# A change to a kernel

A Trainium2 kernel in Tile for eight cores. Each change is traced through the code before it is run; then its result is given, and at the end why.

## The inputs

From the reference program:

~~~python
D_MODEL = 1024
BATCH = 1
SEQ = 1024
DEPTH = 1
HEAD_DIM = 64
N_Q_HEADS = 8
N_KV_HEADS = 2
Q_PER_KV = N_Q_HEADS // N_KV_HEADS
ATTN_WIDTH = N_Q_HEADS * HEAD_DIM
KV_WIDTH = N_KV_HEADS * HEAD_DIM
WINDOW = 128
ATTN_BLOCK = WINDOW
CONV_WIDTH = D_MODEL // 2
CONV_KERNEL = 31
MIX_WIDTH = ATTN_WIDTH + CONV_WIDTH
IN_WIDTH = ATTN_WIDTH + 2 * KV_WIDTH + 2 * CONV_WIDTH
N_EXPERTS = 32
TOP_K = 4
D_EXPERT = D_MODEL
SWIGLU_LIMIT = 7.0
SWIGLU_ALPHA = 1.702
EXPERT_BLOCK = 128
RMS_EPS = 1e-5
LN_EPS = 1e-5
kernel_name = "hymba_conformer_swa_sink_moe"
_drawn_inputs = setup_float32
def setup_float32(seed: int = 0) -> dict:
    key = jax.random.key(0)
    ks = jax.random.split(key, 24)
    f32 = jnp.float32
    def nrm(k, shape, scale):
        return jax.random.normal(k, shape, f32) * scale
    L = DEPTH
    return {
        "x": nrm(ks[0], (BATCH, SEQ, D_MODEL), 1.0),
        "g_mix": 1.0 + nrm(ks[1], (L, D_MODEL), 0.02),
        "w_in": nrm(ks[2], (L, D_MODEL, IN_WIDTH), D_MODEL ** -0.5),
        "b_in": nrm(ks[3], (L, IN_WIDTH), 0.02),
        "sinks": nrm(ks[4], (L, N_Q_HEADS), 0.5),
        "w_dw": nrm(ks[5], (L, CONV_KERNEL, CONV_WIDTH), CONV_KERNEL ** -0.5),
        "b_dw": nrm(ks[6], (L, CONV_WIDTH), 0.02),
        "ln_g": 1.0 + nrm(ks[7], (L, CONV_WIDTH), 0.02),
        "ln_b": nrm(ks[8], (L, CONV_WIDTH), 0.02),
        "g_attn_out": 1.0 + nrm(ks[9], (L, ATTN_WIDTH), 0.02),
        "g_conv_out": 1.0 + nrm(ks[10], (L, CONV_WIDTH), 0.02),
        "w_out": nrm(ks[11], (L, MIX_WIDTH, D_MODEL), MIX_WIDTH ** -0.5),
        "b_out": nrm(ks[12], (L, D_MODEL), 0.02),
        "g_ffn": 1.0 + nrm(ks[13], (L, D_MODEL), 0.02),
        "w_router": nrm(ks[14], (L, D_MODEL, N_EXPERTS), D_MODEL ** -0.5),
        "b_router": nrm(ks[15], (L, N_EXPERTS), 0.01),
        "w1": nrm(ks[16], (L, N_EXPERTS, D_MODEL, 2 * D_EXPERT), D_MODEL ** -0.5),
        "b1": nrm(ks[17], (L, N_EXPERTS, 2 * D_EXPERT), 0.02),
        "w2": nrm(ks[18], (L, N_EXPERTS, D_EXPERT, D_MODEL), D_EXPERT ** -0.5),
        "b2": nrm(ks[19], (L, N_EXPERTS, D_MODEL), 0.02),
        "g_final": 1.0 + nrm(ks[20], (D_MODEL,), 0.02),
    }
def setup_float32(seed=0):
    import zlib
    import numpy as np
    out = dict(_drawn_inputs(seed))
    spreads = {}
    factors = {'sinks': 4.76, 'b_router': 2.713, 'b1': 6.849, 'b2': 7.955, 'g_final': 2.95}
    for name, (base, spread) in spreads.items():
        noise = np.random.default_rng([zlib.crc32(name.encode()), seed]).standard_normal(out[name].shape)
        drawn = base * np.exp(spread * noise) if base else spread * noise
        out[name] = __import__('jax').numpy.asarray(drawn.astype(out[name].dtype))
    for name, factor in factors.items():
        out[name] = (out[name] * factor).astype(out[name].dtype)
    return out
def setup_inputs():
    return {k: jnp.asarray(v).astype(jnp.bfloat16) for k, v in setup_float32(0).items()}
~~~

## The kernel

This version passes the check below. Parts that the changes do not touch are left out, as marked.

~~~python
# ... lines 1 to 6 stand in the diff
ALU = mybir.AluOpType
AX = mybir.AxisListType
SH = ("core_a", "core_b", "hbm")
# ... lines 10 to 15 stand in the diff
        "b1": (None, SH, None),
        "w2": (None, SH, None, None),
    }
def kernel(tc, ins, outs):
    nc = tc.nc
    V, S, T, P = nc.vector, nc.scalar, nc.tensor, nc.gpsimd
# ... lines 22 to 28 stand in the diff
    mk = np.zeros((8, 128, 272), np.float32)
    mk[:, :, :128] = np.where(ii[None, :] > ii[:, None], 0.0, NEG)[None]
    mk[:, :, 128:256] = np.where(ii[None, :] <= ii[:, None], 0.0, NEG)[None]
    mk[0, :, :128] = NEG
    mk[1:, :, 256] = 1.0
    mask_t = nc.inline_tensor(mk.reshape(1024, 272).astype(bfnp), name="mask_t")
    tid_t = nc.inline_tensor((ii[:, None] + 128 * np.arange(8)[None, :]).astype(np.float32), name="tid_t")
    pid = nc.sync.partition_id()
    from contextlib import ExitStack
    with ExitStack() as stk:
        keep = stk.enter_context(tc.tile_pool(name="keep", bufs=1))
        dpool = stk.enter_context(tc.tile_pool(name="dram", bufs=1, space=DRAM))
        wpool = stk.enter_context(tc.tile_pool(name="wp", bufs=1))
        h_all = dpool.tile([1024, 1024], bf, name="h_all")
        part = [dpool.tile([1152, 512], bf, name=f"part{i}") for i in range(2)]
        identf = keep.tile([128, 161], f32, name="identf")
        mhalf = keep.tile([128, 1], f32, name="mhalf")
        ident = keep.tile([128, 128], bf, name="ident")
        x_mid = keep.tile([128, 1024], f32, name="x_mid")
        gfinB = keep.tile([128, 1024], bf, name="gfinB")
        b1T = keep.tile([128, 2, 32], f32, name="b1T")
        b2s = keep.tile([32, 1024], bf, name="b2s")
        GT = keep.tile([32, 128], f16, name="GT")
        cnt_i = keep.tile([128, 8], i32, name="cnt_i")
# ... lines 53 to 62 stand in the diff
            r = pool.tile([128, 1], f32, name="rs_r", tag="rs_r", bufs=8)
            P.tensor_tensor(r[:], v[:], mhalf[:], op=ALU.pow)
            if post != 1.0:
                V.tensor_scalar(r[:], r[:], post, None, op0=ALU.mult)
            return r
        def after(d, other, why):
            tc.add_manual_dep(d.ins, other.ins.name,
                              mybir.DependencyInfo(mybir.DependencyClass.Sync, mybir.DependencyReason.DATA), reason=why)
        wchunks = []
        prev = []
        extra = []
        gatekeeper = []
        def load_chunk():
# ... lines 76 to 82 stand in the diff
            if c < 4:
                src = ins["w1"][0, e].rearrange("(k p) f -> p k f", p=128)[:, :, c * 512:(c + 1) * 512]
            else:
                src = ins["w2"][0, e].rearrange("(k p) f -> p k f", p=128)[:, :, (c - 4) * 512:(c - 3) * 512]
            for h in range(2):
                d = nc.sync.dma_start(out=t[:, 4 * h:4 * h + 4, :], in_=src[:, 4 * h:4 * h + 4, :])
                if len(prev) >= 3:
                    after(d, prev[-3], "keep the DMA queue short")
                if gatekeeper:
                    after(d, gatekeeper[0], "let the routing exchange go first")
                prev.append(d)
            wchunks.append(t)
        with ExitStack() as sa:
            A = sa.enter_context(tc.tile_pool(name="A", bufs=1))
            psA = sa.enter_context(tc.tile_pool(name="psA", bufs=1, space=PSUM))
# ... lines 98 to 108 stand in the diff
            rows = A.tile([1, 4864], bf, name="rows")
            wr = A.tile([128, 8, 32], bf, name="wr")
            b1r = A.tile([32, 256], bf, name="b1r")
# ... lines 112 to 121 stand in the diff
            for nme, src in (("b_v", ins["b_in"][0:1, 640:768]), ("sinks", ins["sinks"][0:1, :]),
                             ("b_dw", ins["b_dw"][0:1, :]), ("ln_g", ins["ln_g"][0:1, :]), ("ln_b", ins["ln_b"][0:1, :]),
                             ("b_out", ins["b_out"][0:1, :]), ("g_ffn", ins["g_ffn"][0:1, :]),
                             ("b_router", ins["b_router"][0:1, :]), ("g_final", ins["g_final"][:].unsqueeze(0))):
                n = src.shape[1]
                offs[nme] = (o, o + n)
                rowsrc.append((rows[0:1, o:o + n], src))
                o += n
            P.dma_start(out=wd[:], in_=ins["w_dw"][0])
# ... lines 131 to 143 stand in the diff
                d = nc.sync.dma_start(out=w_in[:, :, a:b], in_=w_in_r[:, :, a:b])
# ... lines 145 to 159 stand in the diff
            uT = A.tile([128, 8, 256], f16, name="uT")
            vT = A.tile([128, 38], f32, name="vT")
            xs = {}
            V.tensor_copy(ident[:], id16)
            for ti, xt in ((1, xo), (0, xh)):
                sq = A.tile([128, 1024], bf, name="sq", tag="sq", bufs=1)
                ssq = A.tile([128, 1], f32, name="ssq", tag="ssq", bufs=2)
                S.activation(sq[:], xt[:], AF.Square, accum_out=ssq[:])
                r = rstd(A, ssq[:], 1024, 1e-5)
                u = A.tile([128, 1024], f16, name="u", tag="u", bufs=2)
                V.tensor_scalar(u[:], xt[:], r[:], None, op0=ALU.mult)
                xs[ti] = u
                if ti == 1:
                    vps = tr([128, 1024], bf, "vps")
                    T.transpose(vps[:, 0:38], vr[0:38, :], ident[0:38, 0:38])
                    V.tensor_copy(vT[:], vps[:, 0:38])
# ... lines 176 to 183 stand in the diff
            qT = A.tile([128, 4, 128], f16, name="qT")
            perm = A.tile([128, 128], f16, name="perm")
            V.tensor_copy(perm[:, 0:64], cbs[:, 64:128])
            V.tensor_copy(perm[:, 64:128], cbs[:, 0:64])
            skB = A.tile([128, 8], f32, name="skB")
            psk = mm([128, 512], "bc")
            T.matmul(psk[:, 0:8], lhsT=ones_bf[0:1, :], rhs=row("sinks"), start=True, stop=True)
            S.copy(skB[:].rearrange("p (g b a) -> p g a b", g=2, b=2), psk[:, 0:8].rearrange("p (g a b) -> p g a b", g=2, a=2))
            pk = mm([128, 256], "pk")
            for k in range(8):
                T.matmul(pk[:], lhsT=w_in[:, k, 512:640], rhs=uT[:, k, :], start=k == 0, stop=k == 7)
            V.tensor_scalar(kT[:], pk[:], vT[:, 12:13], None, op0=ALU.add)
            for ti in range(2):
                pv = mm([128, 128], "pv")
                T.matmul(pv[:], lhsT=ones_bf[0:1, :], rhs=row("b_v"), start=True, stop=False)
# ... lines 199 to 204 left out
            av_h = []
# ... lines 206 to 214 left out
            def att_scores(g):
                sc = psA.tile([128, 4, 256], f32, name="sc", tag="sc")
                for b in range(2):
                    T.matmul(sc[:, 2 * b:2 * b + 2, :], lhsT=ident[:], rhs=mask[:, 0:256].unsqueeze(1).to_broadcast([128, 2, 256]),
                             start=True, stop=False)
                    for a in range(2):
                        h = 4 * g + 2 * a + b
                        ks = kT if g == b else kTs
                        T.matmul(sc[:, 2 * b + a, :], lhsT=qT[64 * b:64 * b + 64, h // 2, :], rhs=ks[64 * b:64 * b + 64, :],
                                 start=False, stop=a == 1)
                gs = slice(4 * g, 4 * g + 4)
                mx = A.tile([128, 4], f32, name="mx", tag="mx", bufs=2)
                V.reduce_max(mx[:], sc[:], axis=AX.X)
                V.tensor_tensor(mx[:], mx[:], skB[:, gs], op=ALU.max)
                V.tensor_scalar(negm[:, gs], mx[:], -1.0, None, op0=ALU.mult)
                V.tensor_tensor(es[:, gs], skB[:, gs], mx[:], op=ALU.subtract)
                pr = A.tile([128, 4, 256], f16, name="pr", tag="pr", bufs=2)
                for j in range(4):
                    S.activation(pr[:, j, :], sc[:, j, :], AF.Exp, bias=negm[:, 4 * g + j:4 * g + j + 1],
                                 accum_out=den[:, 4 * g + j:4 * g + j + 1])
# ... lines 235 to 241 stand in the diff
                    for kt in range(2):
                        T.transpose(pt[:, 2 * j + kt, :], pr[:, j, kt * 128:(kt + 1) * 128], id16)
                pts = A.tile([128, 8, 128], f16, name="pts", tag="pts", bufs=2)
                V.tensor_copy(pts[:], pt[:])
                for j in range(4):
                    h = 4 * g + 2 * (j % 2) + j // 2
                    for kt in range(2):
                        T.matmul(av[:, h * 64:(h + 1) * 64], lhsT=pts[:, 2 * j + kt, :], rhs=vS[:, kt, 64 * g:64 * g + 64],
                                 start=kt == 0, stop=kt == 1)
            uc = A.tile([128, 4, 158], f16, name="uc")
            bgh = A.tile([128, 4], f32, name="bgh")
            V.tensor_scalar(bgh[:], vT[:, 18:22], 0.5, None, op0=ALU.mult)
            hmf = A.tile([128, 1], f32, name="hmf")
            V.tensor_copy(hmf[:], mask[:, 256:257])
            def conv_in(c):
                pa = mm([128, 158], "pa")
                pg = mm([128, 158], "pg")
                for k in range(8):
                    T.matmul(pa[:], lhsT=w_in[:, k, 768 + c * 128:896 + c * 128], rhs=uT[:, k, 98:256], start=k == 0, stop=k == 7)
                for k in range(8):
                    T.matmul(pg[:], lhsT=w_in[:, k, 1280 + c * 128:1408 + c * 128], rhs=uT[:, k, 98:256], start=k == 0, stop=k == 7)
                th = A.tile([128, 158], f32, name="th", tag="th", bufs=2)
                aa = A.tile([128, 158], f32, name="aa", tag="aa", bufs=2)
                S.activation(th[:], pg[:], AF.Tanh, bias=bgh[:, c:c + 1], scale=0.5)
# ... lines 266 to 286 stand in the diff
            for j in range(2, 4):
                q_proj(j)
            make_diag(0)
            conv_in(0)
            pr1 = att_scores(1)
            make_diag(1)
            conv_in(1)
            att_out(0, pr0)
            conv_taps(0)
# ... lines 296 to 298 left out
            S.activation(es[:], es[:], AF.Exp)
            V.tensor_tensor(den[:], den[:], es[:], op=ALU.add)
# ... lines 301 to 309 left out
            def branch_T(src, gcol, base):
                tp = tr([128, 8, 128], f16, "tpb")
# ... lines 312 to 315 left out
            def branch_rms(src, pre, post):
                sq = A.tile([128, 1024], bf, name="sq", tag="sq", bufs=1)
# ... lines 318 to 326 left out
            gffnB = A.tile([128, 1024], bf, name="gffnB")
            brB = A.tile([128, 32], f32, name="brB")
            xb = x_mid
            def bcast(dst, nme, a, b):
                p = mm([128, 512], "bc")
                T.matmul(p[:, 0:b - a], lhsT=ones_bf[0:1, :], rhs=row(nme, a, b), start=True, stop=True)
                S.copy(dst, p[:, 0:b - a])
            bcast(lngB[:], "ln_g", 0, 512)
            bcast(lnbB[:], "ln_b", 0, 512)
            for hf in range(2):
                sl = slice(hf * 512, (hf + 1) * 512)
                pb = mm([128, 512], "bc")
                T.matmul(pb[:], lhsT=ones_bf[0:1, :], rhs=row("b_out", hf * 512, hf * 512 + 512), start=True, stop=True)
                V.tensor_tensor(xb[:, sl], pb[:], xo[:, sl], op=ALU.add)
            for hf in range(2):
                bcast(gffnB[:, hf * 512:(hf + 1) * 512], "g_ffn", hf * 512, hf * 512 + 512)
            bcast(brB[:], "b_router", 0, 32)
            PA = psA.tile([128, 4, 256], f32, name="PA", tag="sc")
            for hf in range(2):
                for k in range(4):
# ... lines 347 to 359 stand in the diff
            S.activation(tz[:], z[:], AF.Tanh, scale=0.5)
            cn = A.tile([128, 512], f16, name="cn")
# ... lines 362 to 368 stand in the diff
                    T.matmul(po[:], lhsT=mixT[:, k, :], rhs=w_out[:, k, hf * 512:(hf + 1) * 512], start=k == 4, stop=k == 7)
                sl = slice(hf * 512, (hf + 1) * 512)
# ... lines 371 to 421 stand in the diff
            sl = mm([128, 36], "sl")
            T.matmul(sl[:], lhsT=upper, rhs=mb[:].rearrange("p r j -> p (r j)"), start=True, stop=False)
            for r in range(8):
                T.matmul(sl[:, (r + 1) * 4:36].rearrange("p (r j) -> p r j", j=4), lhsT=ones_bf[:],
                         rhs=mb[:, r:r + 1, :].to_broadcast([128, 8 - r, 4]), start=False, stop=r == 7)
            Vt = A.tile([128, 8, 4, 3], f16, name="Vt")
            V.memset(Vt[:, :, :, 2], 1.0)
            V.tensor_copy(Vt[:, :, :, 0], tid[:].unsqueeze(2).to_broadcast([128, 8, 4]))
            V.tensor_scalar(Vt[:, :, :, 1], Gr[:], 0.5, None, op0=ALU.mult)
            slf = A.tile([128, 32], f32, name="slf")
            V.scalar_tensor_tensor(slf[:], mb[:, 0:8, :].rearrange("p r j -> p (r j)"), -4096.0, sl[:, 0:32], op0=ALU.mult, op1=ALU.add)
# ... lines 433 to 441 stand in the diff
            for j in range(4):
                oh = []
                for r in range(8):
                    ohs = A.tile([128, 256], f16, name="ohs", tag="ohs", bufs=8)
                    V.tensor_scalar(ohs[:], iota, slf[:, r * 4 + j:r * 4 + j + 1], None, op0=ALU.is_equal)
                    oh.append(ohs)
                for m in range(2):
# ... lines 449 to 455 stand in the diff
            V.scalar_tensor_tensor(sidx[:], vld[:], identf[:, 160:161], tokf[:], op0=ALU.mult, op1=ALU.add)
            b1ps = tr([128, 1024], bf, "b1ps")
            for g in range(2):
                T.transpose(b1ps[:, g * 32:(g + 1) * 32], b1r[:, g::2], ident[0:32, 0:32])
            V.tensor_copy(b1T[:].rearrange("p a b -> p (a b)"), b1ps[:, 0:64])
            V.tensor_scalar(b1T[:, 1, :], b1T[:, 1, :], 1.0, None, op0=ALU.add)
            for hf in range(2):
                bcast(gfinB[:, hf * 512:(hf + 1) * 512], "g_final", hf * 512, hf * 512 + 512)
# ... lines 464 to 490 stand in the diff
                    n = eng.value_load(cnt_i[0:1, col + e:col + e + 1], min_val=1, max_val=hi)
                    reg = eng.shape_register(e + col)
# ... lines 493 to 501 stand in the diff
                for m in range(2):
                    P.indirect_dma_start(out=xg[(e % 2) * 2 + m][:], out_offset=None, in_=h_all[:, :],
                                         in_offset=bass.IndirectOffsetOnAxis(ap=gidx[:, e * 2 + m:e * 2 + m + 1], axis=0))
            def transposes(e):
                xT = M.tile([128, 8, 256], bf, name="xT", tag="xT", bufs=2)
                for m in range(2):
                    g = xg[(e % 2) * 2 + m]
                    tp = psM.tile([128, 8, 128], bf, name="tpm", tag="tpm", bufs=2)
                    for k in range(8):
                        T.transpose(tp[:, k, :], g[:, k * 128:(k + 1) * 128], ident[:])
                    (V.tensor_copy if m == 0 else S.copy)(xT[:, :, m * 128:(m + 1) * 128], tp[:])
                return xT
            def mm1(e, xT):
                ac = act[e % 2]
                for ft in range(8):
                    w = wchunks[e * 6 + ft // 2]
                    ph = psM.tile([128, 2, 256], f32, name="ph", tag="ph", bufs=3)
                    for gl_ in range(2):
                        for k in range(8):
                            c0 = (ft % 2) * 256 + gl_
                            T.matmul(ph[:, gl_, :].shape_from_register(shT[e]), lhsT=w[:, k, c0:c0 + 255:2],
                                     rhs=xT[:, k, :].shape_from_register(shT[e]), start=k == 0, stop=k == 7)
                    a, b, c = (sw[ft % 2][:, q, :] for q in range(3))
                    bc = e * 8 + ft
                    V.tensor_scalar(a.shape_from_register(shV[e]), ph[:, 0, :].shape_from_register(shV[e]),
                                    b1T[:, 0, bc:bc + 1], 7.0, op0=ALU.add, op1=ALU.min)
                    S.activation(c.shape_from_register(shS[e]), a.shape_from_register(shS[e]), AF.Tanh, scale=0.851)
                    V.tensor_scalar(b.shape_from_register(shV[e]), ph[:, 1, :].shape_from_register(shV[e]),
                                    b1T[:, 1, bc:bc + 1], 8.0, op0=ALU.add, op1=ALU.min)
# ... lines 531 to 556 stand in the diff
            for e in range(4):
                mm1(e, xT)
                if e < 3:
                    xT = transposes(e + 1)
                    if e + 2 < 4:
                        gather(e + 2)
                mm2(e)
# ... lines 564 to 593 stand in the diff
~~~

## The check

Each version is built for the chip and then run in the instruction-level simulator with its race detector on. The run must end, and the outputs must be finite and agree with the reference within bounds. A version can fail by a data race, a semaphore race, a deadlock, NaN or inf, wrong values, a read of memory that it has not written, or a refusal by the build. The simulator fills memory that was never written with NaN and refuses most reads of bytes that still belong to an earlier tile. Tile gives a tile its slot at its first write; tiles of one tag take their slots in the order in which the code first writes them, while other ready work may be reordered; a deadlock over slots is found when the kernel is built.

## Change 1, to the kernel above

~~~diff
--- before.py
+++ after.py
@@ -1,6 +1,8 @@
 import numpy as np
 import ml_dtypes
 from concourse import bass, mybir
+from concourse.libnrt import ArmIdentity
+from concourse.kernels.custom_comms.operand import get_peer_info
 dt = mybir.dt
 bf, f32, f16, i32, u32 = dt.bfloat16, dt.float32, dt.float16, dt.int32, dt.uint32
 AF = mybir.ActivationFunctionType
@@ -10,6 +12,13 @@
 GROUPS = [list(range(8))]
 CAP = 256
 NEG = -1e30
+def physical_of(arm, rank):
+    node = arm.logical - arm.logical % 8 + rank
+    for k in range(128):
+        other = ArmIdentity(k, n=128)
+        if other.logical == node:
+            return other.pa
+    raise ValueError(node)
 def input_shard_spec():
     return {
         "w1": (None, SH, None, None),
@@ -22,7 +31,8 @@
     PSUM, DRAM = bass.MemoryType.PSUM, bass.MemoryType.DRAM
     bfnp = ml_dtypes.bfloat16
     ii = np.arange(128)
-    cb = np.concatenate([np.eye(128), ii[:, None] < ii[None, :], np.tile(np.arange(256)[None, :], (128, 1))], axis=1)
+    cb = np.concatenate([np.eye(128), ii[:, None] < ii[None, :], np.tile(np.arange(256)[None, :], (128, 1)),
+                         (ii[:, None] % 64) == np.arange(64)[None, :]], axis=1)
     cb_t = nc.inline_tensor(cb.astype(np.float16), name="cb_t")
     cf = np.concatenate([np.eye(128), np.tile(np.arange(32)[None], (128, 1)), 1024.0 + ii[:, None]], axis=1)
     cf_t = nc.inline_tensor(cf.astype(np.float32), name="cf_t")
@@ -53,10 +63,12 @@
         gidx = keep.tile([128, 8], u32, name="gidx")
         sidx = keep.tile([128, 8], u32, name="sidx")
         gate = keep.tile([128, 8], f32, name="gate")
+        yr = [keep.tile([128, 1024], bf, name=f"yr{i}") for i in range(2)]
+        sw = [keep.tile([128, 3, 256], bf, name=f"sw{i}") for i in range(2)]
         SLOT = 8192
         w_in = wpool.tile([128, 8, 1792], bf, name="w_in", offset=6 * SLOT)
-        diag = wpool.tile([128, 4, 31, 128], f16, name="diag", offset=10 * SLOT)
-        w_out = wpool.tile([128, 8, 1024], bf, name="w_out", offset=14 * SLOT)
+        diag = wpool.tile([128, 4, 31, 64], f16, name="diag", offset=10 * SLOT)
+        w_out = wpool.tile([128, 8, 1024], bf, name="w_out", offset=12 * SLOT)
         def rstd(pool, ssq, n, eps, post=1.0, pre=1.0):
             v = pool.tile([128, 1], f32, name="rs_v", tag="rs_v", bufs=4)
             V.tensor_scalar(v[:], ssq, pre / n, eps, op0=ALU.mult, op1=ALU.add)
@@ -76,7 +88,7 @@
             i = len(wchunks)
             e, c = divmod(i, 6)
             slot = i if i < 18 else i - 18
-            if slot < 16:
+            if slot < 14:
                 t = wpool.tile([128, 8, 512], bf, name=f"wc{i}", offset=slot * SLOT)
             else:
                 t = extra[0].tile([128, 8, 512], bf, name=f"wc{i}")
@@ -98,11 +110,11 @@
             def tr(shape, dtp, name):
                 return psA.tile(shape, dtp, name=name, tag="tr", bufs=2)
             def mm(shape, name):
-                return psA.tile(shape, f32, name=name, tag="mm", bufs=3)
+                return psA.tile(shape, f32, name=name, tag="mm", bufs=2)
             xh = A.tile([128, 1024], bf, name="xh")
             xo = A.tile([128, 1024], bf, name="xo")
-            cbs = A.tile([128, 512], f16, name="cbs")
-            id16, upper, iota = cbs[:, 0:128], cbs[:, 128:256], cbs[:, 256:512]
+            cbs = A.tile([128, 576], f16, name="cbs")
+            id16, upper, iota, id64 = cbs[:, 0:128], cbs[:, 128:256], cbs[:, 256:512], cbs[:, 512:576]
             vr = A.tile([38, 128], bf, name="vr")
             wd = A.tile([31, 512], bf, name="wd")
             mask = A.tile([128, 272], bf, name="mask")
@@ -112,10 +124,13 @@
             tid = A.tile([128, 8], f32, name="tid")
             nc.sync.dma_start(out=xo[:], in_=ins["x"][0, bass.ds(pid * 128, 128), :])
             nc.scalar.dma_start(out=cbs[:], in_=cb_t[:, :])
+            V.memset(mhalf[:], -0.5)
+            warm = A.tile([128, 1], f32, name="warm")
             nc.sync.dma_start(out=xh[:], in_=ins["x"][0, bass.ds(((pid + 7) % 8) * 128, 128), :])
             for a, b, src in ((0, 8, ins["g_mix"][0]), (8, 22, ins["b_in"][0, :]), (22, 26, ins["g_attn_out"][0]),
                               (26, 30, ins["g_conv_out"][0]), (30, 38, ins["g_ffn"][0])):
-                nc.scalar.dma_start(out=vr[a:b, :], in_=src.rearrange("(a b) -> a b", b=128))
+                (nc.scalar if a < 30 else P).dma_start(out=vr[a:b, :], in_=src.rearrange("(a b) -> a b", b=128))
+            S.activation(warm[:], mhalf[:], AF.Tanh)
             offs = {}
             o = 0
             rowsrc = []
@@ -131,13 +146,7 @@
             for dst, src in rowsrc[:2]:
                 P.dma_start(out=dst, in_=src)
             P.dma_start(out=mask[:], in_=mask_t[bass.ds(nc.gpsimd.partition_id() * 128, 128), :])
-            for dst, src in rowsrc[2:]:
-                P.dma_start(out=dst, in_=src)
-            P.dma_start(out=identf[:], in_=cf_t[:, :])
-            P.dma_start(out=wr[:], in_=ins["w_router"][0].rearrange("(k p) e -> p k e", p=128))
-            P.dma_start(out=tid[:], in_=tid_t[:, :])
-            P.dma_start(out=b1r[:], in_=ins["b1"][0].rearrange("e (c n) -> (e c) n", n=256))
-            P.dma_start(out=b2s[:], in_=ins["b2"][0])
+            P.dma_start(out=rowsrc[2][0], in_=rowsrc[2][1])
             w_in_r = ins["w_in"][0].rearrange("(k p) f -> p k f", p=128)
             w_out_r = ins["w_out"][0].rearrange("(k p) f -> p k f", p=128)
             for a, b in ((512, 768), (0, 256), (256, 512), (768, 1024), (1280, 1536), (1024, 1280), (1536, 1792)):
@@ -145,15 +154,25 @@
                 if len(prev) >= 3:
                     after(d, prev[-3], "keep the DMA queue short")
                 prev.append(d)
+            for dst, src in rowsrc[3:]:
+                nc.sync.dma_start(out=dst, in_=src)
+            nc.sync.dma_start(out=identf[:], in_=cf_t[:, :])
+            nc.sync.dma_start(out=wr[:], in_=ins["w_router"][0].rearrange("(k p) e -> p k e", p=128))
+            nc.sync.dma_start(out=tid[:], in_=tid_t[:, :])
+            nc.sync.dma_start(out=b1r[:], in_=ins["b1"][0].rearrange("e (c n) -> (e c) n", n=256))
+            nc.sync.dma_start(out=b2s[:], in_=ins["b2"][0])
             for hf in range(4):
                 d = nc.sync.dma_start(out=w_out[:, hf * 2:hf * 2 + 2, :], in_=w_out_r[:, hf * 2:hf * 2 + 2, :])
                 after(d, prev[-3], "keep the DMA queue short")
                 prev.append(d)
             ones_bf = A.tile([128, 128], f16, name="ones_bf")
             V.memset(ones_bf[:], 1.0)
-            V.memset(mhalf[:], -0.5)
             zt = A.tile([128, 512], bf, name="zt")
             V.memset(zt[:], 0.0)
+            for t in sw:
+                V.memset(t[:], 0.0)
+            lg = A.tile([128, 36], f32, name="lg")
+            V.memset(lg[:], -3e38)
             def row(nme, a=0, b=None):
                 s, e = offs[nme]
                 return rows[0:1, s + a:(s + b if b is not None else e)]
@@ -176,8 +195,10 @@
                 tp = tr([128, 8, 128], f16, "tp")
                 for k in range(8):
                     T.transpose(tp[:, k, :], u[:, k * 128:(k + 1) * 128], id16)
-                V.tensor_tensor(uT[:, :, ti * 128:(ti + 1) * 128], tp[:],
-                                vT[:, 0:8].unsqueeze(2).to_broadcast([128, 8, 128]), op=ALU.mult)
+                V.tensor_tensor(uT[:, 0:5, ti * 128:(ti + 1) * 128], tp[:, 0:5, :],
+                                vT[:, 0:5].unsqueeze(2).to_broadcast([128, 5, 128]), op=ALU.mult)
+                for k in range(5, 8):
+                    S.activation(uT[:, k, ti * 128:(ti + 1) * 128], tp[:, k, :], AF.Copy, scale=vT[:, k:k + 1])
             kT = A.tile([128, 256], f16, name="kT")
             kTs = A.tile([128, 256], f16, name="kTs")
             vS = A.tile([128, 2, 128], f16, name="vS")
@@ -235,7 +256,7 @@
                 return pr
             def att_out(g, pr):
                 if not av_h:
-                    av_h.append(mm([128, 512], "av"))
+                    av_h.append(psA.tile([128, 512], f32, name="av", tag="mm", bufs=2))
                 av = av_h[0]
                 pt = tr([128, 8, 128], f16, "pt")
                 for j in range(4):
@@ -266,21 +287,25 @@
                 V.tensor_scalar(aa[:], pa[:], vT[:, 14 + c:15 + c], None, op0=ALU.add)
                 V.scalar_tensor_tensor(uc[:, c, :], th[:], 1.0, aa[:], op0=ALU.add, op1=ALU.mult)
                 V.tensor_scalar(uc[:, c, 0:30], uc[:, c, 0:30], hmf[:], None, op0=ALU.mult)
-            wdT = A.tile([128, 4, 32], f32, name="wdT")
+            wdT = A.tile([128, 4, 32], f16, name="wdT")
             wps = tr([128, 1024], bf, "wps")
             for c in range(4):
                 T.transpose(wps[:, c * 32:c * 32 + 31], wd[:, c * 128:(c + 1) * 128], ident[0:31, 0:31])
             V.tensor_scalar(wdT[:, :, 0:31], wps[:, 0:128].rearrange("p (c t) -> p c t", c=4)[:, :, 0:31], 0.5, None, op0=ALU.mult)
-            cv = psA.tile([128, 512], f32, name="cv", tag="cv")
+            cvs = [psA.tile([128, 4, 64], f32, name=f"cv{h}", tag=f"cv{h}") for h in range(2)]
             def make_diag(c):
-                for t in range(31):
-                    (P if t % 4 == 3 else V).tensor_scalar(diag[:, c, t, :], id16, wdT[:, c, t:t + 1], None, op0=ALU.mult)
+                V.tensor_tensor(diag[:, c], id64.unsqueeze(1).to_broadcast([128, 31, 64]),
+                                wdT[:, c, 0:31].unsqueeze(2).to_broadcast([128, 31, 64]), op=ALU.mult)
             def conv_taps(c):
                 if c == 0:
-                    T.matmul(cv[:], lhsT=ones_bf[0:1, :], rhs=row("b_dw"), start=True, stop=False)
+                    for h in range(2):
+                        T.matmul(cvs[h][:], lhsT=ones_bf[0:1, :],
+                                 rhs=row("b_dw").rearrange("o (c h d) -> o c h d", c=4, h=2)[:, :, h, :], start=True, stop=False)
                 for t in range(31):
-                    T.matmul(cv[:, c * 128:(c + 1) * 128], lhsT=uc[:, c, t:t + 128], rhs=diag[:, c, t, :],
-                             start=False, stop=(t == 30 and c == 3))
+                    for h in range(2):
+                        hs = slice(64 * h, 64 * h + 64)
+                        T.matmul(cvs[h][:, c, :], lhsT=uc[hs, c, t:t + 128], rhs=diag[hs, c, t, :],
+                                 start=False, stop=(t == 30 and c == 3))
             for j in range(2):
                 q_proj(j)
             pr0 = att_scores(0)
@@ -347,13 +372,16 @@
                     T.matmul(PA[:, 2 * hf:2 * hf + 2, :].rearrange("p a b -> p (a b)"), lhsT=mixT[:, k, :],
                              rhs=w_out[:, k, hf * 512:(hf + 1) * 512], start=k == 0, stop=k == 3)
             V.scalar_tensor_tensor(xb[:], PA[:].rearrange("p a b -> p (a b)"), ra[:], xb[:], op0=ALU.mult, op1=ALU.add)
-            st = A.tile([128, 6], f32, name="st")
+            st = A.tile([128, 2, 6], f32, name="st")
             mv = A.tile([128, 2], f32, name="mv")
-            V.bn_stats(st[:], cv[:])
+            for h in range(2):
+                V.bn_stats(st[:, h, :], cvs[h][:].rearrange("p a b -> p (a b)"))
             V.bn_aggr(mv[:], st[:])
             rl = rstd(A, mv[:, 1:2], 1.0, 1e-5)
             z = A.tile([128, 512], f32, name="z")
-            V.tensor_scalar(z[:], cv[:], mv[:, 0:1], rl[:], op0=ALU.subtract, op1=ALU.mult)
+            for h in range(2):
+                V.tensor_scalar(z[:].rearrange("p (c h d) -> p c h d", c=4, h=2)[:, :, h, :], cvs[h][:],
+                                mv[:, 0:1], rl[:], op0=ALU.subtract, op1=ALU.mult)
             V.tensor_tensor(z[:], z[:], lngB[:], op=ALU.mult)
             V.tensor_tensor(z[:], z[:], lnbB[:], op=ALU.add)
             tz = A.tile([128, 512], f32, name="tz")
@@ -362,7 +390,12 @@
             V.scalar_tensor_tensor(cn[:], tz[:], 1.0, z[:], op0=ALU.add, op1=ALU.mult)
             branch_T(cn, 26, 4)
             rc = branch_rms(cn[:], 0.25, 0.5)
+            wrf = A.tile([128, 8, 32], f32, name="wrf")
+            V.tensor_tensor(wrf[:], wr[:], vT[:, 30:38].unsqueeze(2).to_broadcast([128, 8, 32]), op=ALU.mult)
             ss2 = A.tile([128, 2], f32, name="ss2")
+            xmT = A.tile([128, 8, 128], f32, name="xmT")
+            xmg = A.tile([128, 1024], f32, name="xmg")
+            pl = psA.tile([128, 512], f32, name="pl", tag="cv0")
             for hf in range(2):
                 po = mm([128, 512], "po")
                 for k in range(4, 8):
@@ -371,51 +404,46 @@
                 V.scalar_tensor_tensor(x_mid[:, sl], po[:], rc[:], xb[:, sl], op0=ALU.mult, op1=ALU.add)
                 sq = A.tile([128, 1024], bf, name="sq", tag="sq", bufs=1)
                 S.activation(sq[:, 0:512], x_mid[:, sl], AF.Square, accum_out=ss2[:, hf:hf + 1])
+                tf = tr([128, 4, 128], f32, "tf")
+                for k in range(4):
+                    T.transpose(tf[:, k, :], x_mid[:, (4 * hf + k) * 128:(4 * hf + k + 1) * 128], identf[:, 0:128])
+                (V.tensor_copy if hf == 1 else S.copy)(xmT[:, 4 * hf:4 * hf + 4, :], tf[:])
+                V.tensor_tensor(xmg[:, sl], x_mid[:, sl], gffnB[:, sl], op=ALU.mult)
+            for k in range(8):
+                T.matmul(pl[:, 0:32], lhsT=xmT[:, k, :], rhs=wrf[:, k, :], start=k == 0, stop=k == 7)
             ssm = A.tile([128, 1], f32, name="ssm")
             V.tensor_tensor(ssm[:], ss2[:, 0:1], ss2[:, 1:2], op=ALU.add)
             rm = rstd(A, ssm[:], 1024, 1e-5)
-            hb = A.tile([128, 1024], bf, name="hb")
-            V.scalar_tensor_tensor(hb[:], x_mid[:], rm[:], gffnB[:], op0=ALU.mult, op1=ALU.mult)
-            with tc.collective(replica_groups=GROUPS, shared_outs=[h_all[:]], sems=1) as cc:
-                (recv,) = cc.sems
-                inc = cc.remote_dma_broadcast_einops(h_all[:], hb[:], remote_sem=recv, repeat="R p f -> S (R p) f")
-                cc.wait_inc(recv, inc, acquire=[h_all[:]])
-            wrf = A.tile([128, 8, 32], f32, name="wrf")
-            V.tensor_tensor(wrf[:], wr[:], vT[:, 30:38].unsqueeze(2).to_broadcast([128, 8, 32]), op=ALU.mult)
-            xmT = A.tile([128, 8, 128], f32, name="xmT")
+            hb = A.tile([128, 2, 512], bf, name="hb")
+            Gr = A.tile([128, 8, 4], f32, name="Gr")
+            G = A.tile([128, 32], f32, name="G")
             for hf in range(2):
-                tf = tr([128, 4, 128], f32, "tf")
-                for k in range(4):
-                    T.transpose(tf[:, k, :], x_mid[:, (4 * hf + k) * 128:(4 * hf + k + 1) * 128], identf[:, 0:128])
-                S.copy(xmT[:, 4 * hf:4 * hf + 4, :], tf[:])
-            pl = mm([128, 32], "pl")
-            for k in range(8):
-                T.matmul(pl[:], lhsT=xmT[:, k, :], rhs=wrf[:, k, :], start=k == 0, stop=k == 7)
-            lg = A.tile([128, 32], f32, name="lg")
-            V.scalar_tensor_tensor(lg[:], pl[:], rm[:], brB[:], op0=ALU.mult, op1=ALU.add)
+                S.activation(hb[:, hf, :], xmg[:, hf * 512:(hf + 1) * 512], AF.Copy, scale=rm[:])
+            V.scalar_tensor_tensor(lg[:, 0:32], pl[:, 0:32], rm[:], brB[:], op0=ALU.mult, op1=ALU.add)
             m8 = A.tile([128, 8], f32, name="m8")
-            i8 = A.tile([128, 8], u32, name="i8")
-            i8f = A.tile([128, 4], f32, name="i8f")
             nm0 = A.tile([128, 1], f32, name="nm0")
-            V.max(m8[:], lg[:])
+            lgr = A.tile([128, 36], f32, name="lgr")
+            g4 = A.tile([128, 4], f32, name="g4")
+            e32 = A.tile([128, 32], f32, name="e32")
+            gs_ = A.tile([128, 1], f32, name="gs_")
+            V.max(m8[:], lg[:, 0:32])
             V.tensor_scalar(nm0[:], m8[:, 0:1], -1.0, None, op0=ALU.mult)
-            V.max_index(i8[:], m8[:], lg[:])
-            V.tensor_copy(i8f[:], i8[:, 0:4])
-            g4 = A.tile([128, 4], f32, name="g4")
-            gs_ = A.tile([128, 1], f32, name="gs_")
             S.activation(g4[:], m8[:, 0:4], AF.Exp, bias=nm0[:], accum_out=gs_[:])
-            oh4 = A.tile([128, 4, 32], f32, name="oh4")
-            V.tensor_tensor(oh4[:], identf[:, 128:160].unsqueeze(1).to_broadcast([128, 4, 32]), i8f[:].unsqueeze(2).to_broadcast([128, 4, 32]), op=ALU.is_equal)
+            S.activation(e32[:], lg[:, 0:32], AF.Exp, bias=nm0[:])
+            V.memset(m8[:, 4:8], -3e38)
+            V.match_replace(lgr[:], m8[:], lg[:], 3e38)
             V.reciprocal(gs_[:], gs_[:])
-            V.tensor_scalar(g4[:], g4[:], gs_[:], None, op0=ALU.mult)
-            V.tensor_tensor(oh4[:], oh4[:], g4[:].unsqueeze(2).to_broadcast([128, 4, 32]), op=ALU.mult)
-            G = A.tile([128, 32], f32, name="G")
-            gatekeeper.append(V.tensor_reduce(G[:], oh4[:].rearrange("p k e -> p e k"), axis=AX.X, op=ALU.add))
-            Gr = A.tile([128, 8, 4], f32, name="Gr")
-            with tc.collective(replica_groups=GROUPS, shared_outs=[Gr[:]], sems=1) as cc:
-                (recv,) = cc.sems
-                inc = cc.remote_dma_broadcast_einops(Gr[:], G[:], remote_sem=recv, rearrange="R p (S j) -> S p R j")
-                cc.wait_inc(recv, inc, acquire=[Gr[:]])
+            V.tensor_scalar(lgr[:, 0:32], lgr[:, 0:32], 1e38, gs_[:], op0=ALU.is_gt, op1=ALU.mult)
+            gatekeeper.append(V.tensor_tensor(G[:], lgr[:, 0:32], e32[:], op=ALU.mult))
+            with tc.collective(replica_groups=GROUPS, shared_outs=[h_all[:], Gr[:]], sems=3) as cc:
+                hv = h_all[:, :].rearrange("t (a d) -> a t d", a=2)
+                incs = []
+                incs.append(cc.remote_dma_broadcast_einops(hv[0], hb[:, 0, :], remote_sem=cc.sems[0], repeat="R p f -> S (R p) f"))
+                incs.append(cc.remote_dma_broadcast_einops(Gr[:], G[:], remote_sem=cc.sems[1], rearrange="R p (S j) -> S p R j"))
+                incs.append(cc.remote_dma_broadcast_einops(hv[1], hb[:, 1, :], remote_sem=cc.sems[2], repeat="R p f -> S (R p) f"))
+                cc.wait_inc(cc.sems[1], incs[1], acquire=[Gr[:]])
+                cc.wait_inc(cc.sems[0], incs[0], acquire=[h_all[:]])
+                cc.wait_inc(cc.sems[2], incs[2], acquire=[h_all[:]])
             mb = A.tile([128, 9, 4], f16, name="mb")
             V.memset(mb[:], 0.0)
             V.tensor_scalar(mb[:, 0:8, :], Gr[:], 0.0, None, op0=ALU.is_gt)
@@ -433,9 +461,7 @@
             V.tensor_scalar(slf[:], slf[:], 4096.0, None, op0=ALU.add)
             cntf = A.tile([128, 8], f32, name="cntf")
             V.tensor_scalar(cntf[:, 0:4], sl[:, 32:36], 1.0, float(CAP), op0=ALU.max, op1=ALU.min)
-            V.tensor_scalar(cntf[:, 4:8], sl[:, 32:36], 128.0, 511.0, op0=ALU.is_gt, op1=ALU.mult)
-            V.tensor_scalar(cntf[:, 4:8], cntf[:, 4:8], 1.0, None, op0=ALU.add)
-            V.tensor_copy(cnt_i[:], cntf[:])
+            V.tensor_copy(cnt_i[:, 0:4], cntf[:, 0:4])
             vld = A.tile([128, 8], f32, name="vld")
             tokf = A.tile([128, 8], f32, name="tokf")
             pidx = mm([128, 4, 2, 3], "pidx")
@@ -449,7 +475,9 @@
                     for r in range(8):
                         T.matmul(pidx[:, j, m], lhsT=oh[r][:, m * 128:(m + 1) * 128], rhs=Vt[:, r, j], start=r == 0, stop=r == 7)
                 js = slice(2 * j, 2 * j + 2)
-                V.tensor_copy(gidx[:, js], pidx[:, j, :, 0])
+                gk2 = V.tensor_copy(gidx[:, js], pidx[:, j, :, 0])
+                if j == 1:
+                    gatekeeper.append(gk2)
             V.tensor_copy(gate[:].rearrange("p (j m) -> p j m", m=2), pidx[:, :, :, 1])
             V.tensor_scalar(vld[:].rearrange("p (j m) -> p j m", m=2), pidx[:, :, :, 2], -1.0, 1.0, op0=ALU.mult, op1=ALU.add)
             V.tensor_copy(tokf[:].rearrange("p (j m) -> p j m", m=2), pidx[:, :, :, 0])
@@ -464,27 +492,27 @@
             pgt = mm([128, 128], "pgt")
             T.transpose(pgt[0:32, :], G[:], identf[:, 0:128])
             V.tensor_copy(GT[:], pgt[0:32, :])
-            gk = gatekeeper.pop()
+            g_route, g_slots = gatekeeper
+            gatekeeper.clear()
             for i in range(6):
                 load_chunk()
             for hf in range(2):
                 d = nc.sync.dma_start(out=part[hf][:, :].rearrange("(k p) d -> p k d", p=128),
                                       in_=zt[:].unsqueeze(1).to_broadcast([128, 9, 512]))
                 after(d, prev[-3], "keep the DMA queue short")
+                if hf == 1:
+                    after(d, g_route, "let the routing exchange go first")
                 prev.append(d)
-            gatekeeper.append(gk)
+            gatekeeper.append(g_slots)
         with ExitStack() as sm:
             M = sm.enter_context(tc.tile_pool(name="M", bufs=1, reuse_waits="tile"))
             psM = sm.enter_context(tc.tile_pool(name="psM", bufs=1, space=PSUM, reuse_waits="tile"))
             extra.append(M)
             xg = [M.tile([128, 1024], bf, name=f"xg{i}") for i in range(4)]
-            yr = [M.tile([128, 1024], bf, name=f"yr{i}") for i in range(4)]
             act = [M.tile([128, 8, 256], bf, name=f"act{i}") for i in range(2)]
-            sw = [M.tile([128, 3, 256], bf, name=f"sw{i}") for i in range(2)]
-            for t in sw:
+            yT = [M.tile([128, 8, 256], bf, name=f"yT{i}") for i in range(2)]
+            for t in yT:
                 V.memset(t[:], 0.0)
-            for i in (1, 3):
-                P.memset(yr[i][:], 0.0)
             def shapes(eng, col, hi):
                 out = []
                 for e in range(4):
@@ -493,9 +521,9 @@
                     eng.move_shape([reg], [((1, n),)])
                     out.append(reg)
                 return out
-            shT, shT2 = shapes(T, 0, CAP), shapes(T, 4, 512)
+            shT = shapes(T, 0, CAP)
             shV = shapes(V, 0, CAP)
-            shS, shS2 = shapes(S, 0, CAP), shapes(S, 4, 512)
+            shS = shapes(S, 0, CAP)
             while len(wchunks) < 24:
                 load_chunk()
             def gather(e):
@@ -531,26 +559,30 @@
                     V.scalar_tensor_tensor(c, c, 1.0, a, op0=ALU.add, op1=ALU.mult)
                     V.scalar_tensor_tensor(ac[:, ft, :], b, -6.0, c, op0=ALU.max, op1=ALU.mult)
             def mm2(e):
-                ac = act[e % 2]
+                ac, yt = act[e % 2], yT[e % 2]
                 for hf in range(2):
                     w = wchunks[e * 6 + 4 + hf]
+                    for q in range(2):
+                        py = psM.tile([128, 2, 256], f32, name="py", tag="py", bufs=3)
+                        for a in range(2):
+                            dt_ = 2 * q + a
+                            for ft in range(8):
+                                T.matmul(py[:, a, :].shape_from_register(shT[e]), lhsT=w[:, ft, dt_ * 128:(dt_ + 1) * 128],
+                                         rhs=ac[:, ft, :].shape_from_register(shT[e]), start=ft == 0, stop=ft == 7)
+                            S.activation(yt[:, hf * 4 + dt_, :].shape_from_register(shS[e]), py[:, a, :].shape_from_register(shS[e]), AF.Copy)
                     for m in range(2):
-                        py = psM.tile([128, 512], f32, name="py", tag="py", bufs=3)
-                        y = yr[(e % 2) * 2 + m][:, hf * 512:(hf + 1) * 512]
-                        for ft in range(8):
-                            if m == 0:
-                                T.matmul(py[:], lhsT=ac[:, ft, 0:128], rhs=w[:, ft, :], start=ft == 0, stop=ft == 7)
-                            else:
-                                T.matmul(py[:].shape_from_register(shT2[e]), lhsT=ac[:, ft, 128:256],
-                                         rhs=w[:, ft, :].shape_from_register(shT2[e]), start=ft == 0, stop=ft == 7)
+                        tp = psM.tile([128, 8, 128], bf, name="tpm", tag="tpm", bufs=2)
+                        for k in range(4):
+                            T.transpose(tp[:, k, :], yt[:, hf * 4 + k, m * 128:(m + 1) * 128], ident[:])
+                        y = yr[m][:, hf * 512:(hf + 1) * 512]
                         gcol = gate[:, e * 2 + m:e * 2 + m + 1]
+                        yin = tp[:, 0:4, :].rearrange("p a b -> p (a b)")
                         if m == 0:
-                            S.activation(y, py[:], AF.Copy, scale=gcol)
+                            S.activation(y, yin, AF.Copy, scale=gcol)
                         else:
-                            S.activation(y.shape_from_register(shS2[e]), py[:].shape_from_register(shS2[e]), AF.Copy, scale=gcol)
-                    for m in range(2):
+                            V.tensor_scalar(y, yin, gcol, None, op0=ALU.mult)
                         P.indirect_dma_start(out=part[hf][:, :], out_offset=bass.IndirectOffsetOnAxis(ap=sidx[:, e * 2 + m:e * 2 + m + 1], axis=0),
-                                             in_=yr[(e % 2) * 2 + m][:, hf * 512:(hf + 1) * 512], in_offset=None, compute_op=ALU.add)
+                                             in_=y, in_offset=None, compute_op=ALU.add)
             gather(0)
             gather(1)
             xT = transposes(0)
@@ -564,30 +596,37 @@
         with ExitStack() as sf:
             F = sf.enter_context(tc.tile_pool(name="F", bufs=1, reuse_waits="tile"))
             psF = sf.enter_context(tc.tile_pool(name="psF", bufs=1, space=PSUM, reuse_waits="tile"))
+            Ys = [wpool.tile([128, 8, 512], bf, name=f"Y{hf}", offset=(6 + hf) * SLOT) for hf in range(2)]
+            fin = wpool.tile([128, 8, 1024], bf, name="fin", offset=8 * SLOT)
             x2 = F.tile([128, 1024], f32, name="x2")
             sq = F.tile([128, 512], bf, name="sqf", bufs=2)
             ss = F.tile([128, 2], f32, name="ssf")
-            for hf in range(2):
-                Y = F.tile([128, 8, 512], bf, name=f"Y{hf}")
-                with tc.collective(replica_groups=GROUPS, shared_outs=[Y[:]], sems=1) as cc:
-                    (recv,) = cc.sems
-                    inc = cc.remote_dma_broadcast_einops(Y[:], part[hf][0:1024, :], remote_sem=recv, rearrange="R (S p) f -> S p R f")
-                    cc.wait_inc(recv, inc, acquire=[Y[:]])
-                sl = slice(hf * 512, (hf + 1) * 512)
-                pf = psF.tile([128, 512], f32, name="pf", tag="pf", bufs=2)
-                T.matmul(pf[:], lhsT=GT[:], rhs=b2s[:, sl], start=True, stop=False)
-                for r in range(8):
-                    T.matmul(pf[:], lhsT=ident[:], rhs=Y[:, r, :], start=False, stop=r == 7)
-                V.tensor_tensor(x2[:, sl], pf[:], x_mid[:, sl], op=ALU.add)
-                S.activation(sq[:], x2[:, sl], AF.Square, accum_out=ss[:, hf:hf + 1])
-            sm_ = F.tile([128, 1], f32, name="smf")
-            V.tensor_tensor(sm_[:], ss[:, 0:1], ss[:, 1:2], op=ALU.add)
-            rf = rstd(F, sm_[:], 1024, 1e-5)
-            ob = F.tile([128, 1024], bf, name="ob")
-            V.scalar_tensor_tensor(ob[:], x2[:], rf[:], gfinB[:], op0=ALU.mult, op1=ALU.mult)
-            fin = F.tile([128, 8, 1024], bf, name="fin")
-            with tc.collective(replica_groups=GROUPS, shared_outs=[fin[:]], sems=1) as cc:
-                (recv,) = cc.sems
-                inc = cc.remote_dma_broadcast_einops(fin[:], ob[:], remote_sem=recv, repeat="R p f -> S p R f")
-                cc.wait_inc(recv, inc, acquire=[fin[:]])
-            nc.sync.dma_start(out=outs[0][0].rearrange("(r p) f -> p r f", p=128), in_=fin[:])
+            with tc.collective(replica_groups=GROUPS, shared_outs=[Ys[0][:], Ys[1][:], fin[:]], sems=3) as cc:
+                for hf in range(2):
+                    inc = cc.remote_dma_broadcast_einops(Ys[hf][:], part[hf][0:1024, :], remote_sem=cc.sems[hf], rearrange="R (S p) f -> S p R f")
+                    cc.wait_inc(cc.sems[hf], inc, acquire=[Ys[hf][:]])
+                for hf in range(2):
+                    sl = slice(hf * 512, (hf + 1) * 512)
+                    pf = psF.tile([128, 512], f32, name="pf", tag="pf", bufs=2)
+                    T.matmul(pf[:], lhsT=GT[:], rhs=b2s[:, sl], start=True, stop=False)
+                    for r in range(8):
+                        T.matmul(pf[:], lhsT=ident[:], rhs=Ys[hf][:, r, :], start=False, stop=r == 7)
+                    V.tensor_tensor(x2[:, sl], pf[:], x_mid[:, sl], op=ALU.add)
+                    S.activation(sq[:], x2[:, sl], AF.Square, accum_out=ss[:, hf:hf + 1])
+                    V.tensor_tensor(x2[:, sl], x2[:, sl], gfinB[:, sl], op=ALU.mult)
+                sm_ = F.tile([128, 1], f32, name="smf")
+                V.tensor_tensor(sm_[:], ss[:, 0:1], ss[:, 1:2], op=ALU.add)
+                rf = rstd(F, sm_[:], 1024, 1e-5)
+                ob = F.tile([128, 1024], bf, name="ob")
+                V.tensor_scalar(ob[:, 0:640], x2[:, 0:640], rf[:], None, op0=ALU.mult)
+                S.activation(ob[:, 640:1024], x2[:, 640:1024], AF.Copy, scale=rf[:])
+                for arm in tc.SwitchCoreId([mybir.EngineType.Pool, mybir.EngineType.SP], n=128):
+                    r = arm.logical % 8
+                    root = physical_of(arm, 0)
+                    peer = get_peer_info(arm.pa, root)
+                    cc.remote_dma(fin[:, r, :], ob[:], remote_sem=cc.sems[2], pid=peer.peer_pid,
+                                  routing_id=peer.peer_routing_id, dma_engine_mask=peer.peer_dma_mask)
+                    if r == 0:
+                        total = sum(bin(get_peer_info(physical_of(arm, q), root).peer_dma_mask).count("1") for q in range(8))
+                        cc.wait_inc(cc.sems[2], total, acquire=[fin[:]])
+                        nc.sync.dma_start(out=outs[0][0].rearrange("(r p) f -> p r f", p=128), in_=fin[:])
~~~

### Trace

1. Hunks in order.
- Imports; `physical_of` maps a rank to a physical core.
- `cb` gains 64 columns (576 in all).
- `yr` (now two tiles) and `sw` move to `keep`; `diag` becomes [128,4,31,64]; `w_out` moves to slot 12; chunks 14 to 17 go to `extra[0]`.
- PSUM tag "mm" goes from 3 to 2 buffers; `cv` splits into `cv0` and `cv1`.
- `mhalf` memset earlier; small loads move from `P` to `nc.sync`; `lg` padded to 36 columns.
- `uT` scaling split over V and S; `diag` built by one op; conv taps split into K=64 halves; two `bn_stats`.
- Router: `wrf`, `xmT`, `xmg`, `pl` on tag `cv0`; `match_replace` gating; one collective with three semaphores.
- Gatekeepers: two entries. `mm2` is transposed through `yT`. The final collective gathers to rank 0 only.

2. PSUM in `psA`: is there room? `sc` is 4·256·4 = 4096 B, two banks. `tr` takes two, "mm" two, `cv0` and `cv1` one each, which makes 8 of 8. `psM` holds `tpm` 2, `ph` 3, `py` 3, also 8.

3. Does "mm" at two buffers deadlock? `av` holds one slot from `att_out(0, pr0)`, and `conv_in` needs both `pa` and `pg`. The calls `conv_in(0)` and `conv_in(1)` precede `av`. Calls for c=2,3 and the read of `av` stand in lines left out. If `pg` comes before `av`'s reader, it waits for that reader. The reader needs `att_out(1, pr1)`, which uses `tr` slots and `pr1`, `vS`, none of them from `pg`. Other ready work may be issued meanwhile, so no cycle follows from the printed lines. Later pairs `sl`/`pidx` fit: `sl` is last read for `cntf`, and the next "bc" takes its slot.

4. Slots: `w_in` is 28672 B from slot 6, ending at 9.5. `diag` is 4·31·64·2 = 15872 B from slot 10, ending before 12. `w_out` is 16384 B over slots 12 and 13. The pool shrinks by two slots (16384 B). `keep` grows by 2·2048 + 2·1536 = 7168 B, and `A` by roughly 5 KiB (`xmg` 4096, `cbs` 128, others small, less `oh4`). `M` gains two chunks and `yT` but loses `yr` and `sw`; its printed tiles come to about 64 KiB beside 112 KiB of `wpool`. Space closes.

5. Convolution arithmetic. `diag[p,c,t,d]` is `wdT[p,c,t]` where p%64 = d. For h=1, rows 64 to 127 contract into channel c·128+64+d, written to `cvs[1][:, c, d]`. The bias view `(c h d)` agrees, and so does the strided `z` write. Column 31 of `wdT` is unwritten, and every read stops at 0:31. `start=True` clears each bank once; the 31·4 taps per half then add.

6. Row tiles: can two TensorE writes from different row tiles meet in a bank? The Trainium skill states that different row tiles must not access one bank together. Taps for h=0 (rows 0 to 63) write `cvs[0]`, those for h=1 (rows 64 to 127) write `cvs[1]`, separate banks. One residue stays: the bias matmul into `cvs[1]` starts at row 0 with K=1, and the first h=1 tap comes later. In program order the bias for `cvs[1]` is followed by tap h=0, which uses the same low rows and writes 64 columns, then tap h=1. The bias streams 256 columns before tap h=0 can stream through those rows, so an overlap is unlikely. This remains a small risk.

7. `bn_stats` over two halves of 256 each; `bn_aggr` on [128,2,6] combines equal counts. `pl` reuses `cv0` after the `z` read releases it; its first write needs `x_mid`, which already depends on `rc` and so on `z`.

8. Router. `m8[:, 4:8]` becomes -3e38; the readers of the maxima before it, `nm0` and `g4`, take only columns within 0:4, so that overwrite need not follow them. `match_replace` finds the top four in `lg[:, 0:32]` and four pads in `lg[:, 32:36]`, written by the memset. Selected entries pass 1e38 and become 1/sum; times `e32` gives softmax weights. All values are finite in fp32.

9. First collective: three broadcasts, three distinct semaphores, one wait each. `hv[0]` and `hv[1]` are disjoint column halves; `h_all` is gathered after both waits. `hb` is complete before its send. No wait shares increments.

10. Gatekeeper: `g_route, g_slots = gatekeeper` needs exactly two entries; one comes from G, one from `j == 1`. The six early chunks run with a list cleared, so they need no exchange. Later chunks depend on `g_slots`, which depends on the exchange issued elsewhere. No SP instruction feeding the exchange sits behind them: `b1r`, `identf`, `tid` come before `w_out`.

11. Expert loop, e=0, n tokens. `py[:, a, :n]` = w2ᵀ·ac over eight `ft`; S copies n columns to `yT`. Transposes read all 128 columns: beyond n are memset zeros, or finite leftovers from e-2 for e=2,3. Such rows have gate 0 and go to dump rows 1024+p, inside 1152. `y` is wholly written before each scatter, so the dropped `yr` memset is not missed. `cnt_i[:, 4:8]` has no reader now. The reuse of `yr[m]` at e=1 waits on the earlier scatter through tile tracking. Operands are legal: PSUM is written by PE alone, GpSimd touches only SBUF and DRAM.

12. Final block. `Ys` sit in slots 6 and 7, `fin` in 8 and 9. Their former holders, chunks 6 to 9, belong to e=1 and are last read in `mm1(1)` and tile tracked, long done locally. Remote readiness is declared by `shared_outs` naming all three. Every core sends half 0, waits, sends half 1, waits; all follow the same order, so no circular wait. The weights multiply x2 after its square is read.

13. Gather: core r sends `ob` to `fin[:, r, :]` on rank 0, using `cc.sems[2]`. Rank 0 waits for the sum of the mask bit counts of all eight senders, hence only the full total satisfies it. Other ranks neither wait nor read `fin`. Only rank 0 writes `outs`, whereas each core did so before; whether the check reads others is not printed. The semantics of `SwitchCoreId` and of mask increments are unprinted too.

14. Weighing: nothing printed fails for certain. The riskiest new access is the remote write of `fin`, closed by `cc.wait_inc(cc.sems[2], total, acquire=[fin[:]])` before the output DMA. The residues are that arm's semantics and the bias row tile on `cvs[1]`. The forecast is a pass, with moderate confidence.

Verdict before the run: it passes the check (chance of passing: 66 in 100).

### Result

The version passed the check.

## Why change 1 passed

A near version read memory that it had not written, or went out of bounds:

~~~text
concourse.bass_interp.WorkerFailure: Worker process crashed during simulation: 2 (exit code 1), 3 (exit code 1), 4 (exit code 1), 5 (exit code 1), 6 (exit code 1), 7 (exit code 1), 8 (exit code 1)
Worker 2 raised RuntimeError: Attempt to read data for sbuf tensor fin_2615 (id: 194) accessed memory that's potentially conflicting with
- wc8_1297 (line 92, id: 172)
- wc9_1300 (line 92, id: 173)
(Th
~~~

From that version to this one:

~~~diff
--- before.py
+++ after.py
@@ -621,5 +621,5 @@
                 V.tensor_scalar(ob[:, 0:640], x2[:, 0:640], rf[:], None, op0=ALU.mult)
                 S.activation(ob[:, 640:1024], x2[:, 640:1024], AF.Copy, scale=rf[:])
-                for arm in tc.SwitchCoreId([mybir.EngineType.Pool], n=128):
+                for arm in tc.SwitchCoreId([mybir.EngineType.Pool, mybir.EngineType.SP], n=128):
                     r = arm.logical % 8
                     root = physical_of(arm, 0)
@@ -630,3 +630,3 @@
                         total = sum(bin(get_peer_info(physical_of(arm, q), root).peer_dma_mask).count("1") for q in range(8))
                         cc.wait_inc(cc.sems[2], total, acquire=[fin[:]])
-            nc.sync.dma_start(out=outs[0][0].rearrange("(r p) f -> p r f", p=128), in_=fin[:])
+                        nc.sync.dma_start(out=outs[0][0].rearrange("(r p) f -> p r f", p=128), in_=fin[:])
~~~

The easiest place to break was the output read of `fin`. Every core sends its `ob` to `fin[:, r, :]` on rank 0 only (`root = physical_of(arm, 0)`), so on the other seven ranks nothing writes `fin`. It takes 16384 B from `8 * SLOT`, that is slots 8 and 9, where `wc8` and `wc9` stood.

The near version placed the `outs` DMA after the switch, so every core ran it. The message shows workers 2 to 8 crashing, which are likely ranks 1 to 7, and names the conflict with `wc8_1297` and `wc9_1300`. Worker 1, likely rank 0, is not listed.

The passing version puts the DMA under `if r == 0:`. The engine list gains `mybir.EngineType.SP`, the engine on which `nc.sync` issues that DMA. On rank 0, `cc.wait_inc(cc.sems[2], total, acquire=[fin[:]])` makes this later read wait for the full count of all eight senders; the call itself holds no engine.

The deciding rule comes from the check and the message: most reads of bytes that still belong to an earlier tile are refused, this output DMA's read of `fin` among them. On a chip the near version would presumably send old weights to `outs` on the other ranks; not run.

The trace in hindsight. The forecast was right. Step 13 decided it: "Other ranks neither wait nor read `fin`", though step 14 named only the wait and left the `if` out.

Step 12 is false in "sends half 0, waits, sends half 1, waits": `cc.wait_inc` here executes nothing, so the second send is not held by the first count; later accesses of each `Ys[hf]` wait.

Step 4 is false in "roughly 5 KiB" for `A`: the printed gains less `oh4`, `i8`, `i8f` and the smaller `wdT` come to about 3.7 KB before padding.

The result settles for this check the arm semantics and the outputs written by rank 0 alone. Step 3 rested on left-out lines; the build found no slot deadlock. Its "it waits for that reader" goes too far: the printed read of `pa` into `aa` needs no `pg`, so the slot of `pa` may come free for `pg` before `av` is read. Step 6's row-tile doubt on `cvs[1]` raised no report.

To carry over. When an all-to-all result becomes a gather to one rank, check that every read of the destination tile, the output DMA included, moves into that rank's arm, since on the other ranks the slot still holds an earlier tile.
